# A change to a kernel

A Trainium2 kernel in Tile for eight cores. Each change is traced through the code before it is run; then its result is given, and at the end why.

## The inputs

From the reference program:

~~~python
D_MODEL = 1024
BATCH = 1
SEQ = 512
DEPTH = 1
GRID_W = 64
CTX_LEN = 256
D_INNER = 2 * D_MODEL
HEAD_DIM = 64
N_HEADS = D_INNER // HEAD_DIM
N_GROUPS = 8
HPG = N_HEADS // N_GROUPS
D_STATE = 128
SSM_CONV = 4
SSM_PAD = (2, 1)
CHUNK = 128
D_CONF = D_MODEL
CONF_KERNEL = 31
CONF_PAD = (CONF_KERNEL // 2, CONF_KERNEL // 2)
EPS = 1e-6
GN = N_GROUPS * D_STATE
X_END = D_INNER
B_END = X_END + GN
C_END = B_END + GN
DT_END = C_END + 2 * N_HEADS
Z_END = DT_END + D_INNER
GLU_END = Z_END + 2 * D_CONF
CG_END = GLU_END + D_CONF
IN_COLS = CG_END + 2 * D_MODEL
kernel_name = 'hybrid_ssd_conformer_prefix_block'
_first_inputs = setup_float32
_narrow_inputs = setup_float32
~~~

The reference program's inputs, by name, type and shape, before any split over the cores:

~~~text
x: bfloat16 [1, 512, 1024]
c: bfloat16 [1, 1024]
ctx: bfloat16 [1, 256, 1024]
c_ctx: bfloat16 [1024]
w_mod: bfloat16 [1, 1024, 3072]
b_mod: bfloat16 [1, 3072]
norm_w: bfloat16 [1, 1024]
w_in: bfloat16 [1, 1024, 11328]
ssm_conv_w: bfloat16 [1, 4, 4096]
ssm_conv_b: bfloat16 [1, 4096]
dt_bias: bfloat16 [1, 2, 32]
a_log: bfloat16 [1, 2, 32]
d_skip: bfloat16 [1, 32]
ssm_norm_w: bfloat16 [1, 2048]
w_out_ssm: bfloat16 [1, 2048, 1024]
conf_conv_w: bfloat16 [1, 31, 1024]
conf_conv_b: bfloat16 [1, 1024]
conf_ln_w: bfloat16 [1, 1024]
conf_ln_b: bfloat16 [1, 1024]
w_out_conf: bfloat16 [1, 1024, 1024]
w_out: bfloat16 [1, 1024, 1024]
final_norm_w: bfloat16 [1024]
~~~

## The kernel

This version passes the check below.

~~~python
from contextlib import ExitStack
import concourse.bass as bass
import concourse.tile as tile
from concourse.libnrt import PhysicalAddress, get_dma_mask_from_physical, logical_to_physical_core_id
from concourse import mybir
BF = mybir.dt.bfloat16
F32 = mybir.dt.float32
AF = mybir.ActivationFunctionType
ALU = mybir.AluOpType
SH = ("core_a", "core_b", "hbm")
GROUPS = [list(range(8))]
EPS = 1e-6
def input_shard_spec():
    return {
        "x": (None, SH, None),
        "ctx": (None, SH, None),
        "dt_bias": (None, None, SH),
        "a_log": (None, None, SH),
        "d_skip": (None, SH),
        "ssm_norm_w": (None, SH),
        "conf_conv_w": (None, None, SH),
        "conf_conv_b": (None, SH),
        "conf_ln_w": (None, SH),
        "conf_ln_b": (None, SH),
    }
def kernel(tc, ins, outs):
    nc = tc.nc
    V, S, G, T = nc.vector, nc.scalar, nc.gpsimd, nc.tensor
    out = outs[0]
    NS = mybir.DependencyInfo(mybir.DependencyClass.NoSync, mybir.DependencyReason.DATA)
    SY = mybir.DependencyInfo(mybir.DependencyClass.Sync, mybir.DependencyReason.DATA)
    with ExitStack() as st:
        sb = st.enter_context(tc.sbuf_pool(name="sb", bufs=1))
        wk = st.enter_context(tc.sbuf_pool(name="wk", bufs=2))
        psA = st.enter_context(tc.psum_pool(name="psA", bufs=8))
        st.enter_context(tc.manual_schedule())
        def bank(shape, dt=F32):
            return psA.tile(shape, dt, name="pa", tag="a")
        act_set = S.preload_act_table_set
        act = S.activation
        modall = [sb.tile([128, 8, 2], F32, name=f"modall{j}") for j in range(2)]
        gr = sb.tile([128, 8, 128], BF, name="gr")
        stall = sb.tile([128, 8, 24], F32, name="stall")
        tgA = [sb.tile([128, 8, 64], BF, name=f"tgA{b}") for b in range(2)]
        uA = sb.tile([128, 8, 64], BF, name="uA")
        ynA = [sb.tile([128, 8, 64], BF, name=f"ynA{h}") for h in range(2)]
        fall = [sb.tile([128, 8, 256], BF, name=f"fall{h}") for h in range(2)]
        xcA = sb.tile([128, 8, 256], BF, name="xcA")
        shared = [*modall, gr, stall, *tgA, uA, *ynA, *fall, xcA]
        cc = st.enter_context(tc.collective(replica_groups=GROUPS, shared_outs=[t[:] for t in shared], sems=len(shared) + 5))
        xA = [t[:].rearrange("p r f -> p (r f)").rearrange("p (i r f) -> p i r f", i=2, r=8)[:, i] for t in fall for i in range(2)]
        sems = list(cc.sems)
        ALL = dict(repeat="R p f -> S p R f")
        SCAT = dict(rearrange="R p S f -> S p R f")
        def send(dst, src, mode):
            sem = sems.pop(0)
            cc.remote_dma_broadcast_einops(dst[:], src, remote_sem=sem, **mode)
            cc.wait_inc(sem, 16, acquire=[dst[:]])
        PR = sb.tile([8, 128], BF, name="PR")
        PR2 = sb.tile([40, 128], BF, name="PR2")
        G.dma_start(out=PR2[0:8, :], in_=ins["norm_w"][0].rearrange("(k p) -> k p", p=128))
        xb = sb.tile([96, 1024], BF, name="xb")
        S.dma_start(out=xb[0:64, :], in_=ins["x"][0])
        S.dma_start(out=xb[64:96, :], in_=ins["ctx"][0])
        S.dma_start(out=PR[0:8, :], in_=ins["c"][0].rearrange("(k p) -> k p", p=128))
        act_set("natural_log_exp_and_others")
        psync = nc.sync.partition_id()
        wmv = ins["w_mod"][0].rearrange("(k p) c -> p k c", p=128)
        wmod = sb.tile([128, 8, 256], BF, name="wmod", tag="tM")
        wmg = sb.tile([128, 8, 128], BF, name="wmg")
        nc.sync.dma_start(out=wmod[:], in_=wmv[:, :, bass.ds(psync * 256, 256)])
        nc.sync.dma_start(out=PR2[8:32, :], in_=ins["b_mod"][0].rearrange("(k p) -> k p", p=128))
        nc.sync.dma_start(out=PR2[32:40, :], in_=ins["c_ctx"][:].rearrange("(k p) -> k p", p=128))
        wv = ins["w_in"][0].rearrange("(k p) c -> p k c", p=128)
        wx = sb.tile([128, 8, 256], BF, name="wx", tag="tWX")
        wxv = wv[:, :, bass.ds(psync * 256, 256)]
        nc.sync.dma_start(out=wx[:], in_=wxv)
        def wload(name, base, mul, n):
            w = sb.tile([128, 8, n], BF, name=name, tag="t" + name.upper())
            src = wv[:, :, bass.ds(psync * mul + base, n)] if mul else wv[:, :, base:base + n]
            return w, nc.sync.dma_start(out=w[:], in_=src)
        P2 = sb.tile([64, 128], BF, name="P2")
        nc.sync.dma_start(out=P2[0:31, :], in_=ins["conf_conv_w"][0])
        nc.sync.dma_start(out=P2[31:32, :], in_=ins["conf_conv_b"][:, :])
        nc.sync.dma_start(out=P2[32:33, :], in_=ins["conf_ln_w"][:, :])
        nc.sync.dma_start(out=P2[33:34, :], in_=ins["conf_ln_b"][:, :])
        nc.sync.dma_start(out=P2[34:36, :], in_=ins["ssm_norm_w"][0].rearrange("(k p) -> k p", p=128))
        small = sb.tile([128, 20], BF, name="small")
        nc.sync.dma_start(out=small[:, 0:8], in_=ins["dt_bias"][0].rearrange("a b -> (a b)").partition_broadcast(128))
        nc.sync.dma_start(out=small[:, 8:16], in_=ins["a_log"][0].rearrange("a b -> (a b)").partition_broadcast(128))
        ident = sb.tile([128, 128], BF, name="ident")
        G.memset(ident[:], 0.0)
        G.affine_select(out=ident[:], in_=ident[:], compare_op=ALU.not_equal, fill=1.0, base=0,
                        pattern=[[-1, 128]], channel_multiplier=1)
        CWr = sb.tile([8, 512], BF, name="CWr")
        cw = ins["ssm_conv_w"][0]
        cb = ins["ssm_conv_b"]
        ones = sb.tile([128, 128], BF, name="ones")
        onesf = sb.tile([128, 128], F32, name="onesf")
        eps = sb.tile([128, 1], F32, name="eps")
        V.memset(eps[:], EPS)
        V.memset(ones[:], 1.0)
        V.memset(onesf[:], 1.0)
        inv256 = sb.tile([128, 128], BF, name="inv256")
        V.memset(inv256[:], 1.0 / 256)
        mhalf = sb.tile([128, 8], F32, name="mhalf")
        V.memset(mhalf[:], -0.5)
        RP = sb.tile([128, 2, 4, 776], BF, name="RP", tag="tRP")
        for lo, hi in ((0, 2), (514, 518), (774, 776)):
            V.memset(RP[:, :, :, lo:hi], 0.0)
        pvec = nc.vector.partition_id()
        PC = sb.tile([128, 36], F32, name="PC")
        wcol = sb.tile([128, 4, 8], BF, name="wcol")
        Up = sb.tile([128, 512], BF, name="Up", tag="tUP")
        R = sb.tile([128, 4, 752], BF, name="R", tag="tR")
        Rv = R[:].rearrange("p j (a b) -> p (j a) b", b=94)
        V.memset(Rv[:, :, 0:15], 0.0)
        V.memset(Rv[:, :, 76:94], 0.0)
        V.memset(wcol[96:128, :, 7:8], 0.0)
        def tri(name, dt, cm, step, op):
            m = sb.tile([128, 128], dt, name=name)
            G.affine_select(out=m[:], in_=(onesf if dt == F32 else ones)[:], compare_op=op, fill=0.0, base=0,
                            pattern=[[step, 128]], channel_multiplier=cm)
            return m
        Qf = tri("Qf", BF, -1, 1, ALU.is_ge)
        Qb = tri("Qb", BF, 1, -1, ALU.is_ge)
        Pf = tri("Pf", BF, 1, -1, ALU.is_gt)
        Pb = tri("Pb", BF, -1, 1, ALU.is_gt)
        I4 = sb.tile([128, 32], BF, name="I4")
        G.tensor_tensor(out=I4[:], in0=ident[:, 0:32], in1=ident[:, 32:64], op=ALU.add)
        for q in range(2, 4):
            G.tensor_tensor(out=I4[:], in0=I4[:], in1=ident[:, 32 * q:32 * q + 32], op=ALU.add)
        ppool = nc.gpsimd.partition_id()
        wu = bank([128, 128])
        def warm(n):
            for _ in range(n):
                T.matmul(wu[:], lhsT=ones[:], rhs=ones[:], start=True, stop=True)
        warm(28)
        pr_ps = bank([128, 128], BF)
        T.transpose(pr_ps[:, 0:8], PR[:], ident[0:8, 0:8])
        warm(11)
        md_ps = bank([128, 2, 2])
        mod1 = [sb.tile([128, 2], F32, name=f"mod1_{j}") for j in range(2)]
        ms = sb.tile([96, 2], F32, name="ms")
        rstd = sb.tile([96, 1], F32, name="rstd")
        xn = sb.tile([96, 96], BF, name="xn")
        jk = sb.tile([96, 1024], BF, name="jk", tag="tJK")
        hT = sb.tile([128, 8, 768], BF, name="hT", tag="tH")
        sc = sb.tile([128, 2, 8], BF, name="sc")
        Ax = sb.tile([128, 2, 8], F32, name="Ax")
        Sx = sb.tile([128, 2, 8], F32, name="Sx")
        PRT = sb.tile([128, 40], F32, name="PRT")
        def silu_in(j, src):
            ce = sb.tile([128, 8], F32, name=f"ce{j}")
            act(ce[:], src, AF.Exp, scale=-1.0)
            return ce
        def silu_out(j, ce, src):
            V.tensor_scalar(out=ce[:], in0=ce[:], scalar1=1.0, scalar2=None, op0=ALU.add)
            V.reciprocal(ce[:], ce[:])
            V.tensor_tensor(out=sc[:, j, :], in0=ce[:], in1=src, op=ALU.mult)
        def mod_mm(j):
            for b in range(2):
                for k in range(8):
                    T.matmul(md_ps[:, b, j:j + 1], lhsT=wmod[:, k, 128 * b:128 * b + 128], rhs=sc[:, j, k:k + 1],
                             start=(k == 0), stop=(k == 7))
        act(jk[:, 0:496], xb[:, 0:496], AF.Square, scale=1.0 / 32, accum_out=ms[:, 0:1])
        V.scalar_tensor_tensor(out=jk[:, 496:1024], in0=xb[:, 496:1024], scalar=1.0 / 1024, in1=xb[:, 496:1024],
                               op0=ALU.mult, op1=ALU.mult, accum_out=ms[:, 1:2])
        V.tensor_scalar(out=ms[:, 1:2], in0=ms[:, 1:2], scalar1=EPS, scalar2=None, op0=ALU.add)
        c0 = silu_in(0, pr_ps[:, 0:8])
        silu_out(0, c0, pr_ps[:, 0:8])
        act(rstd[:], ms[:, 0:1], AF.Ln, bias=ms[:, 1:2])
        act(rstd[:], rstd[:], AF.Exp, scale=-0.5)
        V.tensor_scalar(out=xn[:], in0=ident[0:96, 0:96], scalar1=rstd[:], scalar2=None, op0=ALU.mult)
        xps = [bank([128, 4, 96]) for _ in range(2)]
        xs = [sb.tile([128, n, 64], BF, name=f"xs{n}") for n in (1, 3, 4)]
        xc = sb.tile([128, 8, 32], BF, name="xc")
        def x_turn(lo, hi):
            for k in range(lo, hi):
                T.matmul(xps[k // 4][:, k % 4, :], lhsT=xb[:, 128 * k:128 * k + 128], rhs=xn[:], start=True, stop=True)
        x_turn(0, 4)
        S.copy(xs[0][:], xps[0][:, 0:1, 0:64])
        S.copy(xs[1][:], xps[0][:, 1:4, 0:64])
        mod_mm(0)
        V.tensor_copy(mod1[0][:], md_ps[:, :, 0])
        x_turn(4, 8)
        S.copy(xs[2][:], xps[1][:, :, 0:64])
        T.transpose(pr_ps[:, 16:56], PR2[:], ident[0:40, 0:40])
        V.tensor_copy(PRT[:], pr_ps[:, 16:56])
        c1 = silu_in(1, PRT[:, 32:40])
        act(c1[:], c1[:], AF.Ln, bias=1.0)
        act(c1[:], c1[:], AF.Exp, scale=-1.0)
        V.tensor_scalar(out=PRT[:, 16:24], in0=PRT[:, 16:24], scalar1=1.0, scalar2=None, op0=ALU.add)
        for k, n, i, o in ((0, 1, 0, 0), (1, 1, 1, 0), (2, 2, 1, 1), (4, 2, 2, 0), (6, 2, 2, 2)):
            send(xA[k // 2][:, :, 64 * (k % 2):64 * (k % 2) + 64 * n], xs[i][:, o:o + n].rearrange("p k t -> p (k t)"), ALL)
            if k == 0:
                send(modall[0], mod1[0][:], ALL)
        G.dma_start(out=CWr[0:4, 0:256], in_=cw[:, bass.ds(ppool * 256, 256)])
        G.dma_start(out=CWr[4:5, 0:256], in_=cb[:, bass.ds(ppool * 256, 256)])
        for lo, src in ((0, cw), (4, cb)):
            n = src.shape[0]
            G.dma_start(out=CWr[lo:lo + n, 256:512].rearrange("t (j c) -> t j c", j=2),
                        in_=src[:, 2048:4096].rearrange("t (j c) -> t j c", j=2)[:, :, bass.ds(ppool * 128, 128)])
        def mod_coef(j):
            V.tensor_tensor(out=Ax[:, j, :], in0=modall[j][:, 4:8, :], in1=PRT[:, 16:24], op=ALU.add)
            V.tensor_tensor(out=Sx[:, j, :], in0=modall[j][:, 0:4, :], in1=PRT[:, 8:16], op=ALU.add)
            return V.tensor_tensor(out=Ax[:, j, :], in0=Ax[:, j, :], in1=PRT[:, 0:8], op=ALU.mult)
        def modulate(j, k, eng):
            if j == 0:
                dst = hT[:, k, 0:512].rearrange("p (r t) -> p r t", t=64)
                src = xA[k // 2].rearrange("p r (k t) -> p k r t", t=64)[:, k % 2]
            else:
                dst = hT[:, k, 512:768].rearrange("p (r t) -> p r t", t=32)
                src = xcA[:].rearrange("p r (k t) -> p k r t", t=32)[:, k]
            if eng == 0:
                return act(dst, src, AF.Identity, bias=Sx[:, j, k:k + 1], scale=Ax[:, j, k:k + 1])
            else:
                return V.tensor_scalar(out=dst, in0=src, scalar1=Ax[:, j, k:k + 1], scalar2=Sx[:, j, k:k + 1],
                                op0=ALU.mult, op1=ALU.add)
        i_coef = mod_coef(0)
        V.tensor_tensor(out=sc[:, 1, :], in0=c1[:], in1=PRT[:, 32:40], op=ALU.mult)
        warm(21)
        mod_mm(1)
        px = [bank([128, 512]) for _ in range(2)]
        for k in range(8):
            i_mod = modulate(0, k, k % 4 != 3)
            for b in range(2):
                T.matmul(px[b][:], lhsT=wx[:, k, 128 * b:128 * b + 128], rhs=hT[:, k, 0:512], start=(k == 0), stop=(k == 7))
            if k == 1:
                V.tensor_copy(mod1[1][:], md_ps[:, :, 1])
                send(modall[1], mod1[1][:], ALL)
            if k == 7:
                p2_ps = bank([128, 64], BF)
                T.transpose(p2_ps[:, 0:36], P2[0:36, :], ident[0:36, 0:36])
                S.copy(PC[:], p2_ps[:, 0:36])
            if k == 3:
                V.tensor_copy(xc[:, 0:4], xps[0][:, :, 64:96])
                S.copy(xc[:, 4:8], xps[1][:, :, 64:96])
                send(xcA, xc[:].rearrange("p k t -> p (k t)"), ALL)
        I2 = sb.tile([128, 64], BF, name="I2")
        G.tensor_tensor(out=I2[:], in0=ident[:, 0:64], in1=ident[:, 64:128], op=ALU.add)
        M4 = sb.tile([128, 128], F32, name="M4")
        G.tensor_copy(M4[:].rearrange("p (a b) -> p a b", b=32), I4[:].unsqueeze(1).broadcast_to([128, 4, 32]))
        wq = [sb.tile([128, 2, 8, 128], BF, name=f"wq{i}", tag=f"tQ{i}") for i in range(2)]
        wgb, wga, wB, wC = (wq[i][:, j] for i in range(2) for j in range(2))
        def qload(w, base):
            gated.append(nc.sync.dma_start(out=w, in_=wv[:, :, bass.ds(psync * 128 + base, 128)]))
        wdt, i_wdt = wload("wdt", 4096, 0, 64)
        gated = [i_wdt]
        qload(wgb, 7232)
        qload(wga, 6208)
        for g in gated:
            tc.add_manual_dep(g.ins, i_coef.ins.name, SY, reason="weights behind the first exchanges")
        gated = []
        qload(wB, 2048)
        qload(wC, 3072)
        for g in gated:
            tc.add_manual_dep(g.ins, i_mod.ins.name, SY, reason="weights behind the first exchanges")
        G.dma_start(out=small[:, 16:20], in_=ins["d_skip"][0].partition_broadcast(128))
        bmr = sb.tile([128, 128], BF, name="bmr")
        G.dma_start(out=bmr[:], in_=ins["b_mod"][0][bass.ds(ppool * 128 + 2048, 128)].partition_broadcast(128))
        scb = sb.tile([128, 8, 32], BF, name="scb")
        G.tensor_copy(scb[:], sc[:, 0, :].unsqueeze(2).broadcast_to([128, 8, 32]))
        for q in range(4):
            n = 8 if q < 3 else 7
            for j in range(4):
                G.tensor_copy(wcol[32 * q:32 * q + 32, j, 0:n], PC[32 * j:32 * j + 32, q:31:4])
        WD = sb.tile([128, 32, 32], BF, name="WD")
        G.tensor_tensor(out=WD[:], in0=wcol[:].rearrange("p j m -> p (j m)").unsqueeze(2).broadcast_to([128, 32, 32]),
                        in1=I4[:].unsqueeze(1).broadcast_to([128, 32, 32]), op=ALU.mult)
        def half(ap, h):
            return ap.rearrange("p (s h t) -> p h s t", h=2, t=32)[:, h]
        wdo = sb.tile([128, 8, 32], BF, name="wdo")
        V.memset(wdo[:], 0.0)
        V.tensor_copy(wdo[:, :, 0:8].rearrange("p k (d r) -> p k d r", d=2),
                      wdt[:].rearrange("p k (d h) -> p k d h", d=2)[:, :, :, bass.ds(pvec * 4, 4)])
        mod_coef(1)
        dth = sb.tile([128, 2, 768], BF, name="dth", tag="tDG")
        def dt_part(lo, n):
            p = bank([128, n])
            for i in range(2):
                for q in range(4):
                    T.matmul(p[32 * q:32 * q + 32, :], lhsT=wdo[:, 4 * i + q, :], rhs=hT[:, 4 * i + q, lo:lo + n],
                             start=(i == 0), stop=(i == 1), skip_group_check=True)
            S.copy(dth[:, 0, lo:lo + n], p[:])
            V.tensor_tensor(out=dth[:, 1, lo:lo + n], in0=p[:], in1=dth[:, 0, lo:lo + n], op=ALU.subtract)
        def dt_mm(c):
            for i in range(2):
                T.matmul(dt_ps[:, c, :], lhsT=dth[:, i, 128 * c:128 * c + 128], rhs=I4[:, 0:8], start=(i == 0), stop=(i == 1))
        def pack(b0, b1, lo, hi):
            for u in range(2):
                p0, q0 = 64 * u, 64 - 64 * u
                V.tensor_copy(RP[q0:q0 + 64, u, b0:b1, lo:hi - 1], RP[p0:p0 + 64, u, b0:b1, lo + 1:hi])
        def fill(b, lo, p, halves=(0, 1), both=False):
            n = p.shape[-1]
            if 0 in halves:
                S.copy(RP[0:64, 0, b, lo:lo + n], p[0:64, :])
            if 1 in halves:
                (S.copy if both else V.tensor_copy)(RP[64:128, 1, b, lo:lo + n], p[64:128, :])
        def proj(w, col, tok0, n):
            p = bank([128, n])
            for k in range(8):
                T.matmul(p[:], lhsT=w[:, k, col:col + 128], rhs=hT[:, k, tok0:tok0 + n], start=(k == 0), stop=(k == 7))
            return p
        dts = sb.tile([128, 6, 8], F32, name="dts")
        da = sb.tile([128, 6, 8], F32, name="da")
        dtr = sb.tile([128, 6, 8], F32, name="dtr")
        sp = sb.tile([128, 6, 8], F32, name="sp")
        aneg = sb.tile([128, 8], F32, name="aneg")
        def dt_chain(lo, n):
            r = dtr[:, lo:lo + n, :]
            s_ = sp[:, lo:lo + n, :]
            V.tensor_tensor(out=r.rearrange("p c (d r) -> p c d r", d=2),
                            in0=dt_ps[:, lo:lo + n, :].rearrange("p c (d r) -> p c d r", d=2),
                            in1=small[:, 0:8].rearrange("p (d r) -> p d r", d=2).unsqueeze(1).broadcast_to([128, n, 2, 4]), op=ALU.add)
            act(s_, r, AF.Abs)
            act(s_, s_, AF.Exp, scale=-1.0)
            act(s_, s_, AF.Ln, bias=1.0)
        def dt_finish(lo, n):
            r = dtr[:, lo:lo + n, :]
            s_ = sp[:, lo:lo + n, :]
            V.scalar_tensor_tensor(out=dts[:, lo:lo + n, :], in0=r, scalar=0.0, in1=s_, op0=ALU.max, op1=ALU.add)
            V.scalar_tensor_tensor(out=da[:, lo:lo + n, :], in0=dts[:, lo:lo + n, :], scalar=-1.0,
                                   in1=aneg[:].unsqueeze(1).broadcast_to([128, n, 8]), op0=ALU.mult, op1=ALU.mult)
        QD = sb.tile([128, 4, 2, 4, 128], BF, name="QD", tag="tGm")
        def qd(c, d):
            for r in range(4):
                if d == 0:
                    V.tensor_scalar(out=QD[:, c, 0, r, :], in0=Qf[:], scalar1=da[:, c, r:r + 1], scalar2=None, op0=ALU.mult)
                else:
                    G.tensor_scalar(out=QD[:, c, 1, r, :], in0=Qb[:], scalar1=da[:, c, 4 + r:5 + r], scalar2=1.0, op0=ALU.mult, op1=ALU.mult)
        dt_part(0, 512)
        act(aneg[:], small[:, 8:16], AF.Exp)
        for b in range(2):
            fill(b, 2, px[b], (0,))
        pb = proj(wgb, 0, 0, 512)
        dt_ps = bank([128, 6, 8])
        for c in range(4):
            dt_mm(c)
        wcg, _ = wload("wcg", 8256, 128, 128)
        nc.sync.dma_start(out=wmg[:], in_=wmv[:, :, bass.ds(psync * 128 + 2048, 128)])
        dt_chain(0, 4)
        for k in range(4):
            modulate(1, k, 1)
        dt_finish(0, 4)
        for c in range(4):
            qd(c, 1)
        da2 = sb.tile([128, 2, 6, 8], BF, name="da2")
        qd(0, 0)
        sg_ = sb.tile([128, 512], F32, name="sg_", tag="tSG")
        qd(1, 0)
        act(sg_[:], pb[:], AF.Abs)
        act(sg_[:], sg_[:], AF.Exp, scale=-1.0)
        act(sg_[:], sg_[:], AF.Ln, bias=1.0)
        V.scalar_tensor_tensor(out=sg_[:], in0=pb[:], scalar=0.0, in1=sg_[:], op0=ALU.min, op1=ALU.subtract)
        modulate(1, 4, 0)
        modulate(1, 5, 0)
        act(sg_[:], sg_[:], AF.Exp)
        modulate(1, 6, 0)
        modulate(1, 7, 0)
        qd(2, 0)
        pa = proj(wga, 0, 0, 512)
        V.tensor_tensor(out=Up[:], in0=pa[:], in1=sg_[:], op=ALU.mult)
        qd(3, 0)
        def taps(j):
            for q in range(4):
                V.tensor_copy(Rv[32 * q:32 * q + 32, 8 * j:8 * j + 8, 15 - q:79 - q],
                              Up[32 * j:32 * j + 32, :].rearrange("p (a b) -> p a b", b=64))
        woc = sb.tile([128, 8, 1024], BF, name="woc")
        wocv = ins["w_out_conf"][0].rearrange("(k p) c -> p k c", p=128)
        nc.sync.dma_start(out=woc[:, 0], in_=wocv[:, 0])
        wz, _ = wload("wz", 4160, 256, 256)
        wgt, _ = wload("wgt", 9280, 256, 256)
        E = sb.tile([128, 4, 512], BF, name="E", tag="tM")
        def seg(c):
            sg = bank([128, 512])
            T.matmul(sg[:], lhsT=Pf[:], rhs=QD[:, c, 0].rearrange("p r l -> p (r l)"), start=True, stop=False)
            T.matmul(sg[:], lhsT=Pb[:], rhs=QD[:, c, 1].rearrange("p r l -> p (r l)"), start=False, stop=True)
            act(E[:, c, :], sg[:], AF.Exp)
        p = proj(wB, 0, 0, 512)
        fill(2, 2, p)
        taps(0)
        p = proj(wC, 0, 0, 512)
        fill(3, 2, p)
        dt_part(512, 256)
        seg(0)
        CWT = sb.tile([128, 4, 5], F32, name="CWT")
        cw_ps = bank([128, 4, 16], BF)
        for b in range(4):
            T.transpose(cw_ps[:, b, 0:5], CWr[0:5, 128 * b:128 * b + 128], ident[0:5, 0:5])
        S.copy(CWT[:], cw_ps[:, :, 0:5])
        dgc = sb.tile([128, 2, 4, 2, 64], BF, name="dgc", tag="tDG")
        CWP = sb.tile([128, 2, 4, 2], F32, name="CWP")
        G.tensor_copy(CWP[0:64, 0], CWT[0:64, :, 0:4:2])
        G.tensor_copy(CWP[64:128, 0], CWT[0:64, :, 1:4:2])
        G.tensor_copy(CWP[0:64, 1], CWT[64:128, :, 1:4:2])
        G.tensor_copy(CWP[64:128, 1], CWT[64:128, :, 0:4:2])
        for b in (2, 3, 0, 1):
            for u in range(2):
                for j in range(2):
                    G.tensor_scalar(out=dgc[:, u, b, j, :], in0=I2[:], scalar1=CWP[:, u, b, j:j + 1], scalar2=1.0, op0=ALU.mult, op1=ALU.mult)
        G.tensor_scalar(out=bmr[:], in0=bmr[:], scalar1=0.5, scalar2=1.0, op0=ALU.mult, op1=ALU.mult)
        dskc = sb.tile([128, 2], F32, name="dskc")
        for h in range(2):
            G.tensor_copy(dskc[64 * h:64 * h + 64, :], small[64 * h:64 * h + 64, 16 + h:20:2])
        dgs = sb.tile([128, 2, 128], BF, name="dgs")
        for b in range(2):
            G.tensor_scalar(out=dgs[:, b, :], in0=ident[:], scalar1=dskc[:, b:b + 1], scalar2=1.0, op0=ALU.mult, op1=ALU.mult)
        for b in range(2):
            fill(b, 2, px[b], (1,), True)
        taps(1)
        p0 = proj(wx, 0, 512, 256)
        for c in range(4, 6):
            dt_mm(c)
        dt_chain(4, 2)
        seg(1)
        taps(2)
        dt_finish(4, 2)
        V.tensor_copy(da2[:, 0], da[:])
        V.tensor_tensor(out=da2[:, 1], in0=da[:], in1=da2[:, 0], op=ALU.subtract)
        nc.sync.dma_start(out=woc[:, 1], in_=wocv[:, 1])
        p1 = proj(wx, 128, 512, 256)
        gq = bank([128, 128])
        for i in range(2):
            for q in range(4):
                T.matmul(gq[32 * q:32 * q + 32, :], lhsT=scb[:, 4 * i + q, :], rhs=wmg[:, 4 * i + q, :],
                         start=(i == 0), stop=(i == 1), skip_group_check=True)
        gpf = sb.tile([128, 2, 128], BF, name="gpf")
        S.copy(gpf[:, 0], gq[:])
        taps(3)
        V.tensor_tensor(out=gpf[:, 1], in0=gq[:], in1=gpf[:, 0], op=ALU.subtract)
        seg(2)
        cs = bank([128, 2, 6, 8])
        for dst, m, lo, hi in ((cs[:, 0], ones, 0, 8), (cs[:, 1, :, 0:4], Qf, 0, 4), (cs[:, 1, :, 4:8], Qb, 4, 8)):
            for i in range(2):
                T.matmul(dst, lhsT=m[:], rhs=da2[:, i, :, lo:hi], start=(i == 0), stop=(i == 1))
        dec = sb.tile([128, 2, 6, 8], F32, name="dec")
        act(dec[:].rearrange("p x a b -> p (x a b)"), cs[:].rearrange("p x a b -> p (x a b)"), AF.Exp)
        csb = sb.tile([128, 2, 6, 8], F32, name="csb")
        V.tensor_copy(csb[:], cs[:])
        we = sb.tile([128, 6, 8], F32, name="we")
        V.tensor_tensor(out=we[:], in0=csb[:, 0], in1=csb[:, 1], op=ALU.subtract)
        V.tensor_tensor(out=we[:, 4, 0:4], in0=we[:, 4, 0:4], in1=csb[:, 0, 5, 0:4], op=ALU.add)
        V.tensor_tensor(out=we[:, 5, 4:8], in0=we[:, 5, 4:8], in1=csb[:, 0, 4, 4:8], op=ALU.add)
        fill(0, 518, p0, both=True)
        act(we[:].rearrange("p a b -> p (a b)"), we[:].rearrange("p a b -> p (a b)"), AF.Exp)
        V.tensor_tensor(out=we[:], in0=we[:], in1=dts[:], op=ALU.mult)
        p_ctx = proj(wB, 0, 512, 256)
        seg(3)
        wo = sb.tile([128, 8, 1024], BF, name="wo")
        wov = ins["w_out"][0].rearrange("(k p) c -> p k c", p=128)
        wosv = ins["w_out_ssm"][0].rearrange("(k p) c -> p k c", p=128)
        for k in (2, 4, 6):
            nc.sync.dma_start(out=woc[:, k:k + 2], in_=wocv[:, k:k + 2])
        pack(2, 4, 0, 516)
        act_set("silu_and_others")
        fill(1, 518, p1, both=True)
        cf = bank([128, 8, 64])
        for m in range(8):
            for j in range(4):
                T.matmul(cf[32 * j:32 * j + 32], lhsT=WD[:, 8 * j + m, :],
                         rhs=R[:, j, :].rearrange("p (a b) -> p a b", b=94)[:, :, 4 * m:4 * m + 64],
                         start=(m == 0), stop=(m == 7), skip_group_check=True)
        uc = sb.tile([128, 512], BF, name="uc")
        act(uc[:], cf[:].rearrange("p a b -> p (a b)"), AF.Identity, bias=PC[:, 31:32])
        fill(2, 518, p_ctx, both=True)
        pack(0, 3, 516, 776)
        pack(0, 2, 0, 516)
        gp = bank([128, 128])
        for i in range(2):
            T.matmul(gp[:], lhsT=ones[:], rhs=gpf[:, i], start=(i == 0), stop=(i == 1))
        grow = sb.tile([128, 128], BF, name="grow")
        V.scalar_tensor_tensor(out=grow[:], in0=gp[:], scalar=0.5 / 32, in1=bmr[:], op0=ALU.mult, op1=ALU.add)
        send(gr, grow[:], ALL)
        xsT = sb.tile([128, 4, 768], BF, name="xsT")
        def conv(b, col, tok0, n):
            cv = bank([128, n])
            for j in range(2):
                for u, r_ in enumerate((RP[:, 0], RP[:, 1])):
                    T.matmul(cv[64 * u:64 * u + 64, :], lhsT=dgc[:, u, b, j, :], rhs=r_[:, b, col + 2 * j:col + 2 * j + n],
                             start=(j == 0), stop=(j == 1), skip_group_check=True)
            return act(xsT[:, b, tok0:tok0 + n], cv[:], AF.Silu, bias=CWT[:, b, 4:5])
        conv(2, 0, 0, 512)
        conv(3, 0, 0, 512)
        ut = bank([128, 4, 128], BF)
        st6 = sb.tile([128, 4, 6], F32, name="st6")
        for i in range(4):
            T.transpose(ut[:, i, :], uc[:, 128 * i:128 * i + 128], ident[:])
        for i in range(4):
            i_st6 = V.bn_stats(st6[:, i, :], ut[:, i, :])
        send(stall, st6[:].rearrange("p a b -> p (a b)"), ALL)
        flight = []
        def paced(g):
            if len(flight) >= 4:
                tc.add_manual_dep(g.ins, flight[-4].ins.name, SY, reason="paced load")
            flight.append(g)
        for k in range(8):
            paced(nc.sync.dma_start(out=wo[:, k], in_=wov[:, k]))
        fnw = sb.tile([128, 256], BF, name="fnw")
        for q in range(4):
            nc.sync.dma_start(out=fnw[32 * q:32 * q + 32, :], in_=ins["final_norm_w"][256 * q:256 * q + 256].partition_broadcast(32))
        wos = []
        for name, n in (("tN", 6), ("tR", 3), ("tQ0", 1), ("tRP", 6)):
            t = sb.tile([128, n, 1024], BF, name="wos" + name, tag=name)
            wos += [t[:, i] for i in range(n)]
        conv(2, 516, 512, 256)
        for b in range(2):
            conv(b, 516, 512, 256)
        for b in range(2):
            conv(b, 0, 0, 512)
        for k in range(16):
            paced(nc.sync.dma_start(out=wos[k], in_=wosv[:, k]))
        xtk = sb.tile([128, 6, 256], BF, name="xtk")
        Btk = sb.tile([128, 6, 128], BF, name="Btk")
        SM = sb.tile([128, 2, 4, 128], BF, name="SM")
        sz = sb.tile([128, 2, 512], BF, name="sz")
        xw = sb.tile([128, 2, 6, 256], BF, name="xw")
        xd = sb.tile([128, 2, 4, 256], BF, name="xd", tag="tWX")
        hst = sb.tile([128, 2, 4, 256], BF, name="hst")
        Gm = sb.tile([128, 2, 4, 512], BF, name="Gm", tag="tGm")
        def mk_xw(d, c, n=1):
            V.tensor_tensor(out=xw[:, d, c:c + n].rearrange("p c (r q) -> p c r q", q=64),
                            in0=xtk[:, c:c + n].rearrange("p c (r q) -> p c r q", q=64),
                            in1=we[:, c:c + n, 4 * d:4 * d + 4].unsqueeze(3).broadcast_to([128, n, 4, 64]), op=ALU.mult)
        un = sb.tile([128, 4, 128], BF, name="un")
        ub = bank([128, 4, 128], BF)
        bt_ps = bank([128, 6, 128], BF)
        for c in range(6):
            T.transpose(bt_ps[:, c, :], xsT[:, 2, 128 * c:128 * c + 128], ident[:])
        S.copy(Btk[:], bt_ps[:])
        tpc = bank([128, 2, 256], BF)
        for c in range(2):
            for b in range(2):
                T.transpose(tpc[:, c, 128 * b:128 * b + 128], xsT[:, b, 512 + 128 * c:640 + 128 * c], ident[:])
        V.tensor_copy(xtk[:, 4:6, :], tpc[:])
        sT = bank([128, 4, 128])
        for c in range(4):
            T.matmul(sT[:, c, :], lhsT=xsT[:, 2, 128 * c:128 * c + 128], rhs=xsT[:, 3, 128 * c:128 * c + 128], start=True, stop=True)
        for d in range(2):
            mk_xw(d, 4, 2)
        sTc = sb.tile([128, 4, 128], BF, name="sTc")
        S.copy(sTc[:], sT[:])
        tpx = bank([128, 4, 256], BF)
        for b in range(2):
            for c in range(4):
                T.transpose(tpx[:, c, 128 * b:128 * b + 128], xsT[:, b, 128 * c:128 * c + 128], ident[:])
        S.copy(xtk[:, 0:4, :], tpx[:])
        for d in range(2):
            V.tensor_tensor(out=SM[:, d], in0=sTc[:], in1=(Qf, Qb)[d][:].unsqueeze(1).broadcast_to([128, 4, 128]), op=ALU.mult)
        for d in range(2):
            mk_xw(d, (0, 3)[d])
        for d in range(2):
            mk_xw(d, 1, 2)
        def mk_xd(d):
            G.tensor_tensor(out=xd[:, d].rearrange("p c (r q) -> p c r q", q=64),
                            in0=xtk[:, 0:4].rearrange("p c (r q) -> p c r q", q=64),
                            in1=dts[:, 0:4, 4 * d:4 * d + 4].unsqueeze(3).broadcast_to([128, 4, 4, 64]), op=ALU.mult)
        mk_xd(0)
        mvr = sb.tile([128, 4, 2], F32, name="mvr")
        st2 = sb.tile([128, 4, 48], F32, name="st2")
        V.tensor_copy(st2[:].rearrange("p i (r s) -> p i r s", s=6), stall[:].rearrange("p r (i s) -> p i r s", s=6))
        for i in range(4):
            V.bn_aggr(mvr[:, i, :], st2[:, i, :])
        lr = sb.tile([128, 4], F32, name="lr")
        V.tensor_scalar(out=lr[:], in0=mvr[:, :, 1], scalar1=EPS, scalar2=None, op0=ALU.add)
        G.tensor_tensor(out=lr[:], in0=lr[:], in1=mhalf[:, 0:4], op=ALU.pow)
        mk_xd(1)
        p = proj(wz, 0, 0, 512)
        act(sz[:, 0, :], p[:], AF.Silu)
        for d in range(2):
            hp = bank([128, 256])
            T.matmul(hp[:], lhsT=Btk[:, 4, :], rhs=xw[:, d, 4, :], start=True, stop=False)
            T.matmul(hp[:], lhsT=Btk[:, 5, :], rhs=xw[:, d, 5, :], start=False, stop=True)
            S.copy(hst[:, d, (0, 3)[d], :], hp[:])
        def step_mm(n):
            kps = bank([128, 2, 256])
            for d in range(2):
                c = (n, 3 - n)[d]
                T.matmul(kps[:, d, :], lhsT=Btk[:, c, :], rhs=xw[:, d, c, :], start=True, stop=True)
            return kps
        def step_dve(n, kps):
            hm = wk.tile([128, 2, 256], F32, name="hm")
            for d in range(2):
                c = (n, 3 - n)[d]
                V.tensor_tensor(out=hm[:, d].rearrange("p (r q) -> p r q", q=64), in0=hst[:, d, c].rearrange("p (r q) -> p r q", q=64),
                                in1=dec[:, 0, c, 4 * d:4 * d + 4].unsqueeze(2).broadcast_to([128, 4, 64]), op=ALU.mult)
            for d in range(2):
                c = (n, 3 - n)[d]
                nx = (c + 1, c - 1)[d]
                V.tensor_tensor(out=hst[:, d, nx, :], in0=hm[:, d], in1=kps[:, d, :], op=ALU.add)
        nb = sb.tile([128, 4], F32, name="nb")
        k0 = step_mm(0)
        step_dve(0, k0)
        V.scalar_tensor_tensor(out=nb[:], in0=mvr[:, :, 0], scalar=-1.0, in1=lr[:], op0=ALU.mult, op1=ALU.mult)
        p = proj(wz, 128, 0, 512)
        act(sz[:, 1, :], p[:], AF.Silu)
        k1 = step_mm(1)
        k2 = step_mm(2)
        step_dve(1, k1)
        step_dve(2, k2)
        scg = sb.tile([128, 512], BF, name="scg")
        p = proj(wcg, 0, 0, 512)
        act(scg[:], p[:], AF.Silu)
        for i in range(4):
            act(un[:, i, :], ut[:, i, :], AF.Identity, bias=nb[:, i:i + 1], scale=lr[:, i:i + 1])
        def mk_G(c):
            for d in range(2):
                (G if c >= 2 else V).tensor_tensor(out=Gm[:, d, c].rearrange("p (r l) -> p r l", r=4), in0=E[:, c].rearrange("p (r l) -> p r l", r=4),
                                in1=SM[:, d, c, :].unsqueeze(1).broadcast_to([128, 4, 128]), op=ALU.mult)
        def scale_wo(eng, k):
            eng.tensor_tensor(out=wo[:, k, :], in0=wo[:, k, :], in1=gr[:].rearrange("p a b -> p (a b)"), op=ALU.mult)
        yo = sb.tile([128, 4, 256], BF, name="yo")
        yt = sb.tile([128, 4, 512], BF, name="yt", tag="tQ1")
        def yadd(c):
            V.tensor_tensor(out=yo[:, c], in0=yt[:, c, 0:256], in1=yt[:, c, 256:512], op=ALU.add)
        def yoff(c):
            p = bank([128, 512])
            for d in range(2):
                T.matmul(p[:, 256 * d:256 * d + 256], lhsT=xsT[:, 3, 128 * c:128 * c + 128], rhs=hst[:, d, c, :], start=True, stop=True)
            V.tensor_tensor(out=yt[:, c].rearrange("p (a q) -> p a q", q=64), in0=p[:].rearrange("p (a q) -> p a q", q=64),
                            in1=dec[:, 1, c, :].unsqueeze(2).broadcast_to([128, 8, 64]), op=ALU.mult)
            if c:
                yadd(c - 1)
        for c in (2, 3, 0, 1):
            mk_G(c)
        tg = sb.tile([128, 2, 512], BF, name="tg")
        def gate(b):
            p = proj(wgt, 128 * b, 0, 512)
            act(tg[:, b, :], p[:], AF.Tanh, scale=0.5)
            send(tgA[b], tg[:, b, :].rearrange("p (s f) -> p s f", s=8), SCAT)
        gate(0)
        scale_wo(G, 5)
        for i in range(4):
            T.transpose(ub[:, i, :], un[:, i, :], ident[:])
        us = sb.tile([128, 512], BF, name="us")
        act(us[:], ub[:].rearrange("p a b -> p (a b)"), AF.Silu, bias=PC[:, 33:34], scale=PC[:, 32:33])
        for c in range(4):
            yoff(c)
        yadd(3)
        uf = sb.tile([128, 512], BF, name="uf")
        V.tensor_tensor(out=uf[:], in0=us[:], in1=scg[:], op=ALU.mult)
        send(uA, uf[:].rearrange("p (s f) -> p s f", s=8), SCAT)
        gate(1)
        for k in (6, 7):
            scale_wo(G, k)
        act_set("natural_log_exp_and_others")
        def ydiag(y, b):
            for c in range(4):
                for d in range(2):
                    for rr in range(2):
                        r = 2 * b + rr
                        T.matmul(y[64 * rr:64 * rr + 64, 128 * c:128 * c + 128], lhsT=xd[:, d, c, 64 * r:64 * r + 64],
                                 rhs=Gm[:, d, c, 128 * r:128 * r + 128], start=(c == 0 and d == 0), stop=False, skip_group_check=True)
        ys = [bank([128, 512]) for _ in range(2)]
        for b in range(2):
            ydiag(ys[b], b)
        yg = sb.tile([128, 2, 2, 256], BF, name="yg", tag="tXN")
        sq = sb.tile([128, 2, 2, 256], BF, name="sq", tag="tSG")
        gl = sb.tile([128, 2, 256], F32, name="gl", tag="tJK")
        grs = sb.tile([128, 2, 256], BF, name="grs")
        ygw = sb.tile([128, 2, 2, 256], BF, name="ygw", tag="tWCG")
        ynS = [sb.tile([128, 8, 2, 32], BF, name=f"ynS{h}") for h in range(2)]
        def yend(h):
            for b in range(2):
                for c in range(4):
                    T.matmul(half(ys[b][:, 128 * c:128 * c + 128], h), lhsT=yo[:, c, 128 * b:128 * b + 128],
                             rhs=half(ident[:], h), start=False, stop=False, skip_group_check=True)
                T.matmul(half(ys[b][:], h), lhsT=dgs[:, b, :], rhs=half(xsT[:, b, 0:512], h), start=False, stop=True, skip_group_check=True)
                V.tensor_tensor(out=yg[:, b, h].rearrange("p (s t) -> p s t", t=32), in0=half(ys[b][:], h), in1=half(sz[:, b], h), op=ALU.mult)
                if b == 1:
                    V.tensor_tensor(out=sq[:, b, h], in0=yg[:, b, h], in1=yg[:, b, h], op=ALU.mult)
                elif h == 0:
                    act(sq[:, b, h], yg[:, b, h], AF.Square)
        def yweight(h):
            for b in range(2):
                V.tensor_scalar(out=ygw[:, b, h], in0=yg[:, b, h], scalar1=PC[:, 34 + b:35 + b], scalar2=None, op0=ALU.mult)
        def gnorm(h):
            gm = bank([128, 256])
            for b in range(2):
                T.matmul(gm[:], lhsT=inv256[:], rhs=sq[:, b, h], start=(b == 0), stop=(b == 1))
            act(gl[:, h], gm[:], AF.Ln, bias=eps[:])
            act(grs[:, h], gl[:, h], AF.Exp, scale=-0.5)
            V.tensor_tensor(out=ynS[h][:].rearrange("p s b t -> p b s t"), in0=ygw[:, :, h].rearrange("p b (s t) -> p b s t", t=32),
                            in1=grs[:, h].rearrange("p (s t) -> p s t", t=32).unsqueeze(1).broadcast_to([128, 2, 8, 32]), op=ALU.mult)
            send(ynA[h], ynS[h][:].rearrange("p s b t -> p s (b t)"), SCAT)
        def own_mm(p, lhs, rhs, first, last):
            for q in range(4):
                T.matmul(p[32 * q:32 * q + 32, :], lhsT=lhs, rhs=rhs[:, 256 * q:256 * q + 256],
                         start=first, stop=last, skip_group_check=True)
        br = sb.tile([128, 2, 2, 256], BF, name="br", tag="tUP")
        def conf_out(h):
            p = bank([128, 256])
            for r in range(8):
                own_mm(p, uA[:, r, 32 * h:32 * h + 32], woc[:, r, :], r == 0, r == 7)
            S.copy(br[:, 0, h], p[:])
        so = [None, None]
        def ssm_mm(h, lo, hi):
            if lo == 0:
                so[h] = bank([128, 256])
            for r in range(lo, hi):
                for b in range(2):
                    own_mm(so[h], ynA[h][:, r, 32 * b:32 * b + 32], wos[2 * r + b], r == 0 and b == 0, r == 7 and b == 1)
        def ssm_copy(h):
            S.copy(br[:, 1, h], so[h][:])
        m2 = sb.tile([128, 2, 2, 4, 32], BF, name="m2")
        mg = sb.tile([128, 2, 2, 4, 32], BF, name="mg")
        bt = {}
        def back_mm(a, h):
            bt[a, h] = [bank([128, 4, 32], BF) for _ in range(2)]
            for j in range(2):
                T.transpose(bt[a, h][j][:].rearrange("p a b -> p (a b)"), br[:, a, h, 128 * j:128 * j + 128], ident[:])
        def back_dve(a, h):
            for j in range(2):
                dst = (m2, mg)[a][:, h, j]
                g = tgA[j][:, 4 * (1 - a):4 * (1 - a) + 4, 32 * h:32 * h + 32]
                V.scalar_tensor_tensor(out=dst, in0=g, scalar=1.0, in1=bt[a, h][j][:], op0=ALU.add, op1=ALU.mult)
            if a:
                V.tensor_tensor(out=mg[:, h, h:], in0=mg[:, h, h:], in1=m2[:, h, h:], op=ALU.add)
        ops = [bank([128, 256]) for _ in range(2)]
        def wout_pre(h):
            for q in range(4):
                T.matmul(ops[h][32 * q:32 * q + 32, :], lhsT=ident[32 * h:32 * h + 32, 32 * h:32 * h + 32], rhs=xb[32 * h:32 * h + 32, 256 * q:256 * q + 256],
                         start=True, stop=False, skip_group_check=True)
        def wout(h, src=mg, js=(0, 1), qs=range(4)):
            for j in js:
                for q in qs:
                    own_mm(ops[h], src[:, h, j, q, :], wo[:, 2 * q + j, :], False, src is mg and j == 1 and q == 3)
        fo = sb.tile([128, 2, 256], BF, name="fo")
        fs = sb.tile([128, 2], F32, name="fs")
        opw = sb.tile([128, 2, 256], F32, name="opw", tag="tJK")
        fr = sb.tile([128, 2], F32, name="fr")
        def final_sum(h):
            jj = wk.tile([128, 256], BF, name="jj")
            act(jj[:], ops[h][:], AF.Square, scale=1.0 / 32, accum_out=fs[:, h:h + 1])
        def weigh(h):
            V.tensor_tensor(out=opw[:, h], in0=ops[h][:], in1=fnw[:], op=ALU.mult)
        def final(h):
            ft = bank([128, 1])
            T.matmul(ft[:], lhsT=M4[:], rhs=fs[:, h:h + 1], start=True, stop=True)
            act(fr[:, h:h + 1], ft[:], AF.Ln, bias=eps[:])
            act(fr[:, h:h + 1], fr[:, h:h + 1], AF.Exp, scale=-0.5)
            V.tensor_scalar(out=fo[:, h], in0=opw[:, h], scalar1=fr[:, h:h + 1], scalar2=None, op0=ALU.mult)
        def store(h):
            dst = out[0].rearrange("(r h t) c -> h t r c", h=2, t=32)[h]
            for q in range(4):
                (nc.sync, (nc.sync, nc.scalar)[h])[q % 2].dma_start(out=dst[:, :, 256 * q:256 * q + 256], in_=fall[h][32 * q:32 * q + 32, :, :])
        yend(0)
        yweight(0)
        wout_pre(0)
        wout_pre(1)
        yend(1)
        gnorm(0)
        yweight(1)
        act(sq[:, 0, 1], yg[:, 0, 1], AF.Square)
        conf_out(0)
        conf_out(1)
        for k in range(3):
            scale_wo(V, k)
        gnorm(1)
        back_mm(0, 0)
        back_dve(0, 0)
        scale_wo(V, 3)
        scale_wo(V, 4)
        ssm_mm(0, 0, 8)
        ssm_copy(0)
        back_mm(0, 1)
        ssm_mm(1, 0, 3)
        back_mm(1, 0)
        back_dve(1, 0)
        back_dve(0, 1)
        ssm_mm(1, 3, 8)
        ssm_copy(1)
        wout(0, mg, (0,))
        back_mm(1, 1)
        wout(0, mg, (1,))
        final_sum(0)
        back_dve(1, 1)
        weigh(0)
        wout(1, m2, (0,))
        wout(1, mg, (0,), (0, 1))
        final(0)
        wout(1, mg, (0,), (2, 3))
        wout(1, mg, (1,))
        final_sum(1)
        weigh(1)
        final(1)
        last = [sems.pop(0) for _ in range(2)]
        for arm in tc.SwitchCoreId([mybir.EngineType.Pool], n=128):
            first = arm.logical - arm.logical % 8
            cores = [logical_to_physical_core_id(first + r, arm.node_id_4, trn_type="TRN2") for r in range(8)]
            to = PhysicalAddress.from_phys(cores[0])
            masks = [get_dma_mask_from_physical(c, cores[0]) for c in cores]
            rank = arm.logical % 8
            for h in range(2):
                cc.remote_dma(fall[h][:, rank, :], fo[:, h], remote_sem=last[h], pid=to.pnc, routing_id=to.rid, dma_engine_mask=masks[rank])
                if rank == 0:
                    cc.wait_inc(last[h], sum(m.bit_count() for m in masks), acquire=[fall[h][:]])
        store(0)
        store(1)
~~~

## The check

Each version is built for the chip and then run in the instruction-level simulator with its race detector on. The run must end, and the outputs must be finite and agree with the reference within bounds. A version can fail by a data race, a semaphore race, a deadlock, NaN or inf, wrong values, a read of memory that it has not written, or a refusal by the build. The simulator fills memory that was never written with NaN and refuses most reads of bytes that still belong to an earlier tile. Tile gives a tile its slot at its first write; tiles of one tag take their slots in the order in which the code first writes them, while other ready work may be reordered; a deadlock over slots is found when the kernel is built.

## Change 1, to the kernel above

~~~diff
--- before.py
+++ after.py
@@ -400,12 +400,6 @@
                 for j in range(2):
                     G.tensor_scalar(out=dgc[:, u, b, j, :], in0=I2[:], scalar1=CWP[:, u, b, j:j + 1], scalar2=1.0, op0=ALU.mult, op1=ALU.mult)
         G.tensor_scalar(out=bmr[:], in0=bmr[:], scalar1=0.5, scalar2=1.0, op0=ALU.mult, op1=ALU.mult)
-        dskc = sb.tile([128, 2], F32, name="dskc")
-        for h in range(2):
-            G.tensor_copy(dskc[64 * h:64 * h + 64, :], small[64 * h:64 * h + 64, 16 + h:20:2])
-        dgs = sb.tile([128, 2, 128], BF, name="dgs")
-        for b in range(2):
-            G.tensor_scalar(out=dgs[:, b, :], in0=ident[:], scalar1=dskc[:, b:b + 1], scalar2=1.0, op0=ALU.mult, op1=ALU.mult)
         for b in range(2):
             fill(b, 2, px[b], (1,), True)
         taps(1)
@@ -436,6 +430,8 @@
                 T.matmul(dst, lhsT=m[:], rhs=da2[:, i, :, lo:hi], start=(i == 0), stop=(i == 1))
         dec = sb.tile([128, 2, 6, 8], F32, name="dec")
         act(dec[:].rearrange("p x a b -> p (x a b)"), cs[:].rearrange("p x a b -> p (x a b)"), AF.Exp)
+        dcb = sb.tile([128, 4, 8], BF, name="dcb")
+        G.tensor_copy(dcb[:], dec[:, 1, 0:4, :])
         csb = sb.tile([128, 2, 6, 8], F32, name="csb")
         V.tensor_copy(csb[:], cs[:])
         we = sb.tile([128, 6, 8], F32, name="we")
@@ -556,6 +552,9 @@
                             in0=xtk[:, 0:4].rearrange("p c (r q) -> p c r q", q=64),
                             in1=dts[:, 0:4, 4 * d:4 * d + 4].unsqueeze(3).broadcast_to([128, 4, 4, 64]), op=ALU.mult)
         mk_xd(0)
+        xdk = sb.tile([128, 4, 256], BF, name="xdk", tag="tR")
+        G.tensor_tensor(out=xdk[:].rearrange("p c (r q) -> p c r q", q=64), in0=xtk[:, 0:4].rearrange("p c (r q) -> p c r q", q=64),
+                        in1=small[:, 16:20].unsqueeze(1).unsqueeze(3).broadcast_to([128, 4, 4, 64]), op=ALU.mult)
         mvr = sb.tile([128, 4, 2], F32, name="mvr")
         st2 = sb.tile([128, 4, 48], F32, name="st2")
         V.tensor_copy(st2[:].rearrange("p i (r s) -> p i r s", s=6), stall[:].rearrange("p r (i s) -> p i r s", s=6))
@@ -611,16 +610,22 @@
             eng.tensor_tensor(out=wo[:, k, :], in0=wo[:, k, :], in1=gr[:].rearrange("p a b -> p (a b)"), op=ALU.mult)
         yo = sb.tile([128, 4, 256], BF, name="yo")
         yt = sb.tile([128, 4, 512], BF, name="yt", tag="tQ1")
+        yp = sb.tile([128, 4, 512], BF, name="yp", tag="tQ0")
         def yadd(c):
             V.tensor_tensor(out=yo[:, c], in0=yt[:, c, 0:256], in1=yt[:, c, 256:512], op=ALU.add)
+        def yskip(c):
+            V.tensor_tensor(out=yo[:, c], in0=yo[:, c], in1=xdk[:, c], op=ALU.add)
         def yoff(c):
             p = bank([128, 512])
             for d in range(2):
                 T.matmul(p[:, 256 * d:256 * d + 256], lhsT=xsT[:, 3, 128 * c:128 * c + 128], rhs=hst[:, d, c, :], start=True, stop=True)
-            V.tensor_tensor(out=yt[:, c].rearrange("p (a q) -> p a q", q=64), in0=p[:].rearrange("p (a q) -> p a q", q=64),
-                            in1=dec[:, 1, c, :].unsqueeze(2).broadcast_to([128, 8, 64]), op=ALU.mult)
+            S.copy(yp[:, c], p[:])
+            V.tensor_tensor(out=yt[:, c].rearrange("p (a q) -> p a q", q=64), in0=yp[:, c].rearrange("p (a q) -> p a q", q=64),
+                            in1=dcb[:, c, :].unsqueeze(2).broadcast_to([128, 8, 64]), op=ALU.mult)
             if c:
                 yadd(c - 1)
+            if c > 1:
+                yskip(c - 2)
         for c in (2, 3, 0, 1):
             mk_G(c)
         tg = sb.tile([128, 2, 512], BF, name="tg")
@@ -632,11 +637,13 @@
         scale_wo(G, 5)
         for i in range(4):
             T.transpose(ub[:, i, :], un[:, i, :], ident[:])
-        us = sb.tile([128, 512], BF, name="us")
-        act(us[:], ub[:].rearrange("p a b -> p (a b)"), AF.Silu, bias=PC[:, 33:34], scale=PC[:, 32:33])
         for c in range(4):
             yoff(c)
         yadd(3)
+        yskip(2)
+        yskip(3)
+        us = sb.tile([128, 512], BF, name="us")
+        act(us[:], ub[:].rearrange("p a b -> p (a b)"), AF.Silu, bias=PC[:, 33:34], scale=PC[:, 32:33])
         uf = sb.tile([128, 512], BF, name="uf")
         V.tensor_tensor(out=uf[:], in0=us[:], in1=scg[:], op=ALU.mult)
         send(uA, uf[:].rearrange("p (s f) -> p s f", s=8), SCAT)
@@ -664,8 +671,7 @@
             for b in range(2):
                 for c in range(4):
                     T.matmul(half(ys[b][:, 128 * c:128 * c + 128], h), lhsT=yo[:, c, 128 * b:128 * b + 128],
-                             rhs=half(ident[:], h), start=False, stop=False, skip_group_check=True)
-                T.matmul(half(ys[b][:], h), lhsT=dgs[:, b, :], rhs=half(xsT[:, b, 0:512], h), start=False, stop=True, skip_group_check=True)
+                             rhs=half(ident[:], h), start=False, stop=True, skip_group_check=True)
                 V.tensor_tensor(out=yg[:, b, h].rearrange("p (s t) -> p s t", t=32), in0=half(ys[b][:], h), in1=half(sz[:, b], h), op=ALU.mult)
                 if b == 1:
                     V.tensor_tensor(out=sq[:, b, h], in0=yg[:, b, h], in1=yg[:, b, h], op=ALU.mult)
~~~

### Trace

1. The diff, in order.
 - Hunk 1 removes `dskc` and `dgs` (GpSimd copies of `small` and a diagonal of the skip weights).
 - Hunk 2 adds `dcb`, [128, 4, 8] BF, a GpSimd copy of `dec[:, 1, 0:4, :]`.
 - Hunk 3 adds `xdk`, [128, 4, 256] BF, in `sb` under tag `tR`, written by GpSimd from `xtk` and `small[:, 16:20]`.
 - Hunk 4 adds `yp`, [128, 4, 512] BF, tag `tQ0`. `yoff` now copies its PSUM bank to `yp` on ScalarE, and multiplies by `dcb` on VectorE. `yskip` adds `xdk` to `yo`.
 - Hunk 5 moves `us` and its Silu after the `yoff` loop and adds `yskip(2)`, `yskip(3)`.
 - Hunk 6 removes the `dgs` matmul and sets `stop=True` on the `yo` matmuls.

2. Removal of `dskc`/`dgs`. Their only reader outside hunk 1 was the matmul with `lhsT=dgs[:, b, :]`, removed in hunk 6. `small[:, 16:20]` is still filled by the `ins["d_skip"][0].partition_broadcast(128)` DMA on the GpSimd queue, and is now read by `xdk`. No name dangles.

3. `dcb`. `dec` is written by `act(dec[:]..., AF.Exp)` on the line directly above. All of it is written, because `cs[:, 0]` and both halves of `cs[:, 1]` are filled by matmuls. The source is SBUF, so GpSimd may read it; the shape [128, 4, 8] matches on both sides. In `yoff`, `dcb[:, c, :].unsqueeze(2).broadcast_to([128, 8, 64])` covers 8 columns, d-major with four heads each; `yp[:, c]` viewed as (a q) has a = 4d + r. This closes: indices agree with the former `dec[:, 1, c, :]`.

4. The skip term's arithmetic. Formerly `dgs` scaled channel 128b + p of `xsT` by a per-head weight. `dskc` took columns 16 + h, step 2, for partitions of half h, so block b, half h used head 2b + h. Now `xdk` view (r q) uses `small[:, 16 + r]` for channels 64r to 64r + 63, with r = 2b + h. Same head. `yo[:, c]` is token-major [128, 256], and the matmul `lhsT=yo[:, c, 128 * b:128 * b + 128]` against the identity turns it into channel by token, so adding `xdk[:, c]` is the same sum in exact arithmetic, with bf16 rounding added. The values look right.

5. `yskip` timing. `yoff(c)` runs `yadd(c - 1)` and then `yskip(c - 2)`. At c = 2: `yadd(1)`, `yskip(0)`, and `yo[:, 0]` came from `yadd(0)` at c = 1. At c = 3: `yadd(2)`, `yskip(1)`. After the loop come `yadd(3)`, `yskip(2)`, `yskip(3)`. Each chunk 0..3 is added and skipped once, in order.

6. Tag `tR`: who holds the slot when `xdk` is first written? The `sb` pool has `bufs=1`. The first tile is `R`, [128, 4, 752] BF. The second is in the list `for name, n in (("tN", 6), ("tR", 3), ("tQ0", 1), ("tRP", 6))`: a tile `wostR`, [128, 3, 1024] BF. It is first written in `paced(nc.sync.dma_start(out=wos[k], in_=wosv[:, k]))`, k = 0..15. With `tN` taking indices 0..5, `wostR` holds wos[6], wos[7], wos[8]. That loop stands before `xtk` is even created, while `xdk` is written later, after `mk_xd(0)`. First writes per tag go in code order: `R`, `wostR`, `xdk`. So `xdk` waits for all accesses of `wostR` to finish.

7. Who reads `wostR`? Only `own_mm(so[h], ynA[h][...], wos[2 * r + b], ...)` in `ssm_mm`. Indices 6, 7, 8 are (r, b) = (3, 0), (3, 1), (4, 0), read for both h. The first call is `ssm_mm(0, 0, 8)`; the last reads are in `ssm_mm(1, 3, 8)`. Could these run before `xdk` exists? They read `ynA[h]`, which arrives by `send(ynA[h], ynS[h]...)` in `gnorm(h)`.

8. Back along that chain. `ynS[h]` is the product of `ygw` and `grs`; `ygw` comes from `yg`; `yg[:, b, h]` is `half(ys[b][:], h)` times `sz`; `ys[b]` takes the matmul with `lhsT=yo[:, c, ...]` for c = 0..3 in `yend(h)`. `yo[:, c]` now needs `yskip(c)`, which reads `xdk[:, c]`. So the circle is: `xdk`'s write waits for the release of `wostR`; the release waits for `ssm_mm`; `ssm_mm` waits for `ynA`; `ynA` waits for `yo`; `yo` waits for `yskip`; `yskip` waits for `xdk`. No line in the circle offers another slot. `xdk` is smaller (2048 bytes against 6144) but shares the single slot, so size does not help.

9. Could the tile be taken in the other order, `xdk` before `wostR`? The paced loads precede the `xdk` write in code, and `xtk`, which `xdk` reads, is itself written after that loop. Code order rules the tag. The circle stands.

10. Tag `tQ0`, the same question for `yp`. Its size is 4 × 512 × 2 = 4096 bytes, equal to `wq0` at 2 × 8 × 128 × 2 = 4096, so space is fine. The order of first writes is `wq0` (`wgb`, `wga`), then `wostQ0` = wos[9] at k = 9 of the paced loop, then `yp` at `S.copy(yp[:, c], p[:])` in `yoff(0)`. wos[9] is read at (r, b) = (4, 1) in `ssm_mm(0, 0, 8)` and `ssm_mm(1, 3, 8)`. Those need `ynA`, hence `yo`, hence `yt`, hence `yp`. This is a second, independent circle. By contrast `yt` uses `tQ1`, which holds only `wB` and `wC`, both read long before by `proj(wB, ...)` and `proj(wC, ...)`, and is absent from the `wos` list.

11. The remaining places. `S.copy(yp[:, c], p[:])` reads one PSUM bank on ScalarE, and bf16 output to SBUF is allowed. `us` moved after `yoff`: `ub` is written by the transposes before, and `uf` reads `us` after it, so order holds. In hunk 6 the `yo` matmuls add with `start=False` to what `ydiag` left; the Trainium skill's PSUM page states that the last-matmul flag has no observable effect on trn2, so four `stop=True` in a row do not alter the sums.

12. Weighing. No wrong index, illegal operand or unwritten read was found. Two slot circles were found, through `tR` and `tQ0`, each closed by data dependences that hold on every schedule. A slot deadlock is found when the kernel is built, ahead of any simulated access, so it would be met first. The forecast is a deadlock.

Verdict before the run: it deadlocks (chance of passing: 3 in 100).

### Result

The version deadlocked.

~~~text
concourse.bass_interp.DeadlockException: Deadlock detected!
Tile xdk_906 (needed by I-907, InstTensorTensor from kernel.py::556) is waiting for a slot of tag 'tR' of pool 'sb' (bufs=1); all of that tag's slots are held by wostR_807.
If the tiles on a line above must be live at the same time, raise bufs= for their tag or give some of them another tag.
Core 0, ins I-917, InstTensorTensor from kernel.py::565 deadlocked waiting for instruction I-907, InstTensorTensor from kernel.py::556 to start in instruction I-917
Core 0, ins I-918, InstTensorTensor from kernel.py::551 deadlocked waiting for instruction I-917, InstTensorTensor from kernel.py::565 to start in instruction I-918
Core 0, ins I-946, InstTensorScalarPtr from kernel.py::593 deadlocked waiting for instruction I-917, InstTensorTensor from kernel.py::565 to complete in instruction I-946
Core 0, ins I-964, InstTensorTensor from kernel.py::584 deadlocked waiting for instruction I-946, InstTensorScalarPtr from kernel.py::593 to start in instruction I-964
Core 0, ins I-965, InstTensorTensor from kernel.py::584 deadlocked waiting for instruction I-964, InstTensorTensor from kernel.py::584 to start in instruction I-965
Core 0, ins I-966, InstTensorTensor from kernel.py::589 deadlocked waiting for instruction I-964, InstTensorTensor from kernel.py::584 to complete in instruction I-966
Core 0, ins I-966, InstTensorTensor from kernel.py::589 deadlocked waiting for instruction I-965, InstTensorTensor from kernel.py::584 to start in instruction I-966
Core 0, ins I-967, InstTensorTensor from kernel.py::589 deadlocked waiting for instruction I-966, InstTensorTensor from kernel.py::589 to start in instruction I-967
Core 0, ins I-969, InstTensorTensor from kernel.py
~~~

## Trying a fix

Step 8 found this circle: `xdk_906` at I-907, line 556, waits for slot `tR`, held by `wostR_807`. Step 10 found the same slip for `yp` on `tQ0`. Both need slots whose last readers come earlier; I-917 and I-918 only queue behind I-907. The message is cut off.

~~~diff
--- before.py
+++ after.py
@@ -553,5 +553,5 @@
                             in1=dts[:, 0:4, 4 * d:4 * d + 4].unsqueeze(3).broadcast_to([128, 4, 4, 64]), op=ALU.mult)
         mk_xd(0)
-        xdk = sb.tile([128, 4, 256], BF, name="xdk", tag="tR")
+        xdk = sb.tile([128, 4, 256], BF, name="xdk", tag="tDG")
         G.tensor_tensor(out=xdk[:].rearrange("p c (r q) -> p c r q", q=64), in0=xtk[:, 0:4].rearrange("p c (r q) -> p c r q", q=64),
                         in1=small[:, 16:20].unsqueeze(1).unsqueeze(3).broadcast_to([128, 4, 4, 64]), op=ALU.mult)
@@ -611,5 +611,5 @@
         yo = sb.tile([128, 4, 256], BF, name="yo")
         yt = sb.tile([128, 4, 512], BF, name="yt", tag="tQ1")
-        yp = sb.tile([128, 4, 512], BF, name="yp", tag="tQ0")
+        yp = sb.tile([128, 4, 512], BF, name="yp", tag="tWZ")
         def yadd(c):
             V.tensor_tensor(out=yo[:, c], in0=yt[:, c, 0:256], in1=yt[:, c, 256:512], op=ALU.add)
~~~

In `tDG`, `xdk` follows `dgc`, last read by the `conv` calls; its 2048 bytes fit the 3072 of `dth`. In `tWZ`, `yp` follows `wz`, last read by `proj(wz, 128, 0, 512)`, at 4096 bytes each. Neither tag serves a `wos` tile, and neither slot grows, so both circles open. The remaining risk is the bf16 rounding of `dcb`, `yp` and `xdk` against the bounds, which seems modest. Chance of passing: 88 in 100.

The patched version passed the check.

The run confirms the cure: with `xdk` in `tDG` and `yp` in `tWZ` the patched version builds and passes; it was not run on a chip. With `dcb`, `yp` and `xdk` in bf16 the outputs stay within the bounds. No run tested the `yp` line alone, so that it was needed rests on step 10. The patch keeps all of the change and gives up no part of it; for their slots the two tiles now wait only for the accesses of `dgc` and `wz`, all of which come earlier.

## Why change 1 failed

The rule: a tile takes its slot at its first write, in code order within a tag, as the stated check says, and the slot is free only when every access of the tile before it is done. So with `bufs=1` no access of the earlier tile may wait for the later one. Before the change the `wos` tiles were the last users of `tR` and `tQ0`, and nothing waited for those slots to be freed.

On a chip. The build stops while the instructions are being ordered, so no program exists and nothing reaches a chip.

The trace in hindsight. The forecast was right. Steps 6 to 8 decided it, naming the pair that the message prints. Recounted, the indices of steps 7 and 10 hold. The trace followed the data circle through `yo`; the printed waits run first through the GpSimd work around `xdk` and from there to VectorE. Step 10's second circle does not appear in the printed part of the message, and no run tested it alone; the patched version does not have it, since `yp` moves to `tWZ`. The values of steps 3 to 5 were not reached in the failing run; the pass of the patched version supports them.

To carry over. When a new tile reuses a tag with one slot, list the tiles first written under that tag before it in code order, and check that no access of the latest one waits for the new tile, through data, through the order of an engine's queue or through any other wait.
